# A change to a kernel

A Trainium2 kernel in Tile for eight cores. Each change is traced through the code before it is run; then its result is given, and at the end why.

## The inputs

From the reference program:

~~~python
D_MODEL = 2048
BATCH = 1
SEQ = 256
DEPTH = 2
PLE_DIM = 256
EPS = 1e-6
QBLK = 128
NEG_INF = -1e30
BIG = 1e6
NSA_HEADS = 8
NSA_KV = 2
NSA_GROUP = NSA_HEADS // NSA_KV
NSA_HD = 128
CMP_STRIDE = 16
CMP_LEN = 2 * CMP_STRIDE
SEL_LEN = 64
SEL_TOPK = 16
WIN = 512
N_BRANCH = 3
DIFF_HEADS = 8
DIFF_QK = 64
DIFF_V = 2 * DIFF_QK
A_Q = NSA_HEADS * NSA_HD
A_KV = NSA_KV * NSA_HD
A_GATE = NSA_HEADS * N_BRANCH
B_QK = DIFF_HEADS * 2 * DIFF_QK
B_V = DIFF_HEADS * DIFF_V
ATTN_IN = A_Q + 6 * A_KV + A_GATE + 2 * B_QK + B_V
MIX_OUT = A_Q + B_V
LRU_W = D_MODEL
LRU_BLOCKS = 8
LRU_BW = LRU_W // LRU_BLOCKS
CONV_W = 4
LRU_C = 8.0
D_FF = -(-8 * D_MODEL // (3 * 256)) * 256
N_ATTN = (DEPTH + 1) // 2
N_REC = DEPTH // 2
kernel_name = "hybrid_nsa_diff_rglru_trunk"
~~~

The reference program's inputs, by name, type and shape, before any split over the cores:

~~~text
x: bfloat16 [1, 256, 2048]
p: bfloat16 [2, 1, 256, 256]
g_mix: bfloat16 [2, 2048]
g_ffn: bfloat16 [2, 2048]
g_ple: bfloat16 [2, 2048]
g_final: bfloat16 [2048]
w_in_attn: bfloat16 [1, 2048, 5656]
cmp_pe_k: bfloat16 [1, 32, 128]
cmp_w1_k: bfloat16 [1, 32, 128, 128]
cmp_w2_k: bfloat16 [1, 128, 128]
cmp_pe_v: bfloat16 [1, 32, 128]
cmp_w1_v: bfloat16 [1, 32, 128, 128]
cmp_w2_v: bfloat16 [1, 128, 128]
diff_lq1: bfloat16 [1, 64]
diff_lk1: bfloat16 [1, 64]
diff_lq2: bfloat16 [1, 64]
diff_lk2: bfloat16 [1, 64]
diff_subln: bfloat16 [1, 8, 128]
w_out_attn: bfloat16 [1, 2048, 2048]
w_in_rec: bfloat16 [1, 2048, 4096]
conv_w: bfloat16 [1, 4, 2048]
conv_b: bfloat16 [1, 2048]
lru_wa: bfloat16 [1, 8, 256, 256]
lru_ba: bfloat16 [1, 2048]
lru_wx: bfloat16 [1, 8, 256, 256]
lru_bx: bfloat16 [1, 2048]
lru_lambda: bfloat16 [1, 2048]
w_out_rec: bfloat16 [1, 2048, 2048]
w_ffn_gate: bfloat16 [2, 2048, 5632]
w_ffn_up: bfloat16 [2, 2048, 5632]
w_ffn_down: bfloat16 [2, 5632, 2048]
w_ple_proj: bfloat16 [2, 256, 2048]
w_ple_gate: bfloat16 [2, 2048, 2048]
~~~

## The kernel

This version passes the check below. Parts that the changes do not touch are left out, as marked.

~~~python
import contextlib
import concourse.bass as bass
from concourse import mybir
A8 = ("core_a", "core_b", "hbm")
BF = mybir.dt.bfloat16
HF = mybir.dt.float16
F32 = mybir.dt.float32
I32 = mybir.dt.int32
ACT = mybir.ActivationFunctionType
ALU = mybir.AluOpType
AX = mybir.AxisListType
RG = [list(range(8))]
EPS = 1e-6
NEG = -1e30
def input_shard_spec():
    return {
        "p": (None, None, None, None),
        "g_ffn": (None, A8),
        "g_ple": (None, A8),
        "g_final": (A8,),
        "cmp_pe_k": (None, A8, None),
        "cmp_w1_k": (None, A8, None, None),
# ... lines 23 to 36 left out
        "w_ffn_down": (None, A8, None),
        "w_ple_proj": (None, None, A8),
        "w_ple_gate": (None, None, A8),
    }
def kernel(tc, ins, outs):
    nc = tc.nc
    V, S, PE, GP, SY = nc.vector, nc.scalar, nc.tensor, nc.gpsimd, nc.sync
    es = contextlib.ExitStack()
    with es:
        cst = es.enter_context(tc.sbuf_pool(name="cst", bufs=1))
# ... lines 47 to 51 left out
        def acc():
            return pacc.tile([128, 4, 128], F32, name="acc")
        def small():
            return psm.tile([128, 128], F32, name="small")
        def trp(n, dt=BF):
            return ptr.tile([128, 8, 128], dt, name="trp" if dt == BF else "trh", tag="trp")
        pid_s = SY.partition_id()
        pid_v = V.partition_id()
        grp_v = V.snap(pid_v // 4)
        identf = cst.tile([128, 128], F32, name="identf")
# ... lines 62 to 64 left out
        ident = cst.tile([128, 128], BF, name="ident")
        V.tensor_copy(ident[:], identf[:])
        identh = cst.tile([128, 128], HF, name="identh")
        V.tensor_copy(identh[:], identf[:])
        onesf = cst.tile([128, 128], F32, name="onesf")
        V.memset(onesf[:], 1.0)
        onec = cst.tile([128, 1], BF, name="onec")
        V.memset(onec[:], 1.0 / 2048.0)
        cmask = cst.tile([128, 128], BF, name="cmask")
# ... lines 74 to 76 left out
        kneg = cst.tile([128, 2, 15], BF, name="kneg")
        kval = cst.tile([128, 2, 15], F32, name="kval")
# ... lines 79 to 84 left out
        SYNC = mybir.DependencyInfo(mybir.DependencyClass.Sync, mybir.DependencyReason.DATA)
        def ld(out, in_, ahead=2, after=None):
            d = SY.dma_start(out=out, in_=in_)
            if len(issued) >= ahead:
                tc.add_manual_dep(d.ins, issued[-ahead], SYNC, reason="pace")
            if after is not None:
                tc.add_manual_dep(d.ins, after.ins.name, SYNC, reason="pace")
            issued.append(d.ins.name)
        def kview(ap):
            return ap.rearrange("(k p) f -> p k f", p=128)
        xN = cst.tile([128, 2, 2048], BF, name="xN", tag="xN")
        xv = ins["x"][0].rearrange("(h p) d -> p h d", p=128)
        win = kview(ins["w_in_attn"][0])
        gm = cst.tile([16, 128], BF, name="gm")
        S.dma_start(out=gm[:], in_=ins["g_mix"][0].rearrange("(j p) -> j p", p=128))
        wkvg = cst.tile([128, 16, 256], BF, name="wkvg", tag="wkvg")
        st = cst.tile([64, 128], BF, name="st")
        GP.memset(st[:], 0.0)
        lq = cst.tile([128, 4, 64], BF, name="lq")
        xs = cst.tile([128, 2, 256], BF, name="xs")
        wqq = cst.tile([128, 4, 16, 128], BF, name="wqq", tag="wqq")
        w1 = cst.tile([128, 2, 4, 128], BF, name="w1")
        w2 = cst.tile([128, 2, 128], BF, name="w2")
        wo = [cst.tile([128, 16, 256], BF, name="wo0", tag="wo"), None]
        CW = (256, 448)
        wgu = [cst.tile([128, 16, 2, CW[c]], BF, name=f"wgu{c}") for c in range(2)]
        wd = [cst.tile([128, 6, 512], BF, name=f"wd{b}") for b in range(4)]
        wgt = cst.tile([128, 16, 2, 64], BF, name="wgt")
        wpg = [None, None]
        wpp = [cst.tile([128, 2, 256], BF, name="wpp0"), None]
        wax = cst.tile([128, 2, 2, 256], BF, name="wax")
        pN = cst.tile([128, 2, 2, 256], BF, name="pN")
        for h in range(2):
            ld(xN[:, h, :], xv[:, h, :], 9)
        for b in range(2):
            ld(wkvg[:, 8 * b:8 * b + 8, :], win[:, 8 * b:8 * b + 8, bass.ds(pid_s * 195 + 1024, 256)], 9)
        def stage_rows(r0, n, src, eng):
            eng.dma_start(out=st[r0:r0 + n, :], in_=src)
        OFF = (2584, 3608, 4632, 0)
        def load_q(i, b, after=None, ahead=2):
            ld(wqq[:, i, 8 * b:8 * b + 8], win[:, 8 * b:8 * b + 8, bass.ds(pid_s * 128 + OFF[i], 128)], ahead, after)
        SY.dma_start(out=st[16:18, :], in_=ins["g_mix"][1, bass.ds(pid_s * 256, 256)].rearrange("(j p) -> j p", p=128))
        for i, nm in enumerate(("diff_lq1", "diff_lk1", "diff_lq2", "diff_lk2")):
            SY.dma_start(out=lq[:, i, :], in_=ins[nm][0].partition_broadcast(128))
        for b in range(2):
            load_q(0, b, ahead=99)
        load_q(1, 0, ahead=99)
        for i, s_ in enumerate(("k", "v")):
            SY.dma_start(out=w1[:, i], in_=ins["cmp_w1_" + s_][0].rearrange("l d e -> d l e"))
            SY.dma_start(out=w2[:, i], in_=ins["cmp_w2_" + s_][0])
        stage_rows(45, 4, ins["cmp_pe_k"][0], SY)
        stage_rows(49, 4, ins["cmp_pe_v"][0], SY)
        stage_rows(44, 1, ins["diff_subln"][0], SY)
        stage_rows(18, 4, ins["g_ffn"].rearrange("i (j p) -> (i j) p", p=128), GP)
        stage_rows(22, 4, ins["g_ple"].rearrange("i (j p) -> (i j) p", p=128), GP)
        stage_rows(26, 2, ins["g_final"].rearrange("(j p) -> j p", p=128), GP)
        stage_rows(28, 8, ins["conv_w"][0].rearrange("w (j p) -> (w j) p", p=128), GP)
        for r0, nm in ((36, "conv_b"), (38, "lru_ba"), (40, "lru_bx"), (42, "lru_lambda")):
            stage_rows(r0, 2, ins[nm][0].rearrange("(j p) -> j p", p=128), GP)
        for b in range(4):
            GP.memset(wd[b][0:64, 5, :], 0.0)
        def load_gu(i, c):
            n = 8 - 4 * c
            return [(wgu[c][:, n * b:n * b + n, g, :], kview(ins[nm][i])[:, n * b:n * b + n, 256 * c:256 * c + CW[c]])
                    for b in range(2 + 2 * c) for g, nm in enumerate(("w_ffn_gate", "w_ffn_up"))]
        def load_dn(i):
            dn = ins["w_ffn_down"][i]
            out = [(wd[b][:, 0:5, :], dn[0:640, 512 * b:512 * b + 512].rearrange("(k p) f -> p k f", p=128)) for b in range(4)]
            return out + [(wd[b][64:128, 5, :], dn[640:704, 512 * b:512 * b + 512]) for b in range(4)]
        def load_ple(i):
            wpg[i] = cst.tile([128, 16, 256], BF, name=f"wpg{i}", tag="wpg")
            if i:
                wpp[1] = cst.tile([128, 2, 256], BF, name="wpp1", tag="sel1")
            return [(wpp[i][:], kview(ins["w_ple_proj"][i]))] + [
                (wpg[i][:, 8 * b:8 * b + 8], kview(ins["w_ple_gate"][i])[:, 8 * b:8 * b + 8]) for b in range(2)]
        def load_wo(i):
            if i:
                wo[1] = cst.tile([128, 16, 256], BF, name="wo1", tag="wo")
            src = kview(ins["w_out_rec" if i else "w_out_attn"][0])
            return [(wo[i][:, 8 * b:8 * b + 8], src[:, 8 * b:8 * b + 8]) for b in ((0, 1) if i else (1, 0))]
        class Ev:
            def __init__(self):
                self.t = None
            def set(self):
                self.t = D.t
        class Driver:
            def __init__(self, start):
                self.free = {e: start for e in ("PE", "V", "A", "Q", "D")}
                self.res = {"acc": 5, "trp": 2, "small": 1}
                self.threads, self.n, self.t, self.now = [], 0, start, 0.0
            def spawn(self, gen, pri, t=None):
                self.n += 1
                th = {"r": self.t if t is None else t, "p": pri, "n": self.n, "g": gen, "q": None}
                self.threads.append(th)
                self.fetch(th)
            def fetch(self, th):
                self.t = th["r"]
                try:
                    th["q"] = next(th["g"])
                except StopIteration:
                    self.threads.remove(th)
            def start_of(self, th):
                q = th["q"]
                if isinstance(q, tuple):
                    return max(th["r"], self.free.get(q[0], 0.0))
                if isinstance(q, str):
                    return max(th["r"], self.now) if self.res[q] else None
                if isinstance(q, float):
                    return max(th["r"], q)
                q = q if isinstance(q, list) else [q]
                if any(e.t is None for e in q):
                    return None
                return max([th["r"]] + [e.t for e in q])
            def step(self):
                best = None
                for th in self.threads:
                    t = self.start_of(th)
                    if t is not None and (best is None or (t, th["p"], th["n"]) < best[0]):
                        best = ((t, th["p"], th["n"]), th)
                if best is None:
# ... lines 205 to 209 left out
                if isinstance(q, tuple):
                    self.free[q[0]] = t + q[1]
                    th["r"] = t + q[1] + (0.0 if q[0] == "PE" else 0.13)
                elif isinstance(q, str):
                    self.res[q] -= 1
                self.fetch(th)
            def run(self):
                while self.threads:
                    self.step()
        D = Driver(13.0)
        def free(res):
            D.res[res] += 1
        def v(n):
            return ("V", (64 + n) / 960)
        def a(n):
            return ("A", 0.19 + n / 1200)
        def mms(ops, step=8, cost=0.064):
            for i in range(0, len(ops), step):
                part = ops[i:i + step]
                yield ("PE", cost * len(part))
                for o, l, r, st_, sp in part:
                    PE.matmul(o, l, r, start=st_, stop=sp)
        def gather(dst, src, cols, a2a=False):
            yield ("Q", 0.1)
            s = cc.sems[sem_i[0]]
            sem_i[0] += 1
            if a2a:
                inc = cc.remote_dma_broadcast_einops(dst, src, remote_sem=s, rearrange="R p S f -> S p R f")
            else:
                inc = cc.remote_dma_broadcast_einops(dst, src, remote_sem=s, repeat="R p f -> S p R f")
            cc.wait_inc(s, inc, acquire=[dst])
            start = max(D.t + 0.4, D.free["D"])
            D.free["D"] = start + cols * 0.0057
            e = Ev()
            e.t = D.free["D"] + 1.5
            return e
        def newton(x, h, key):
            y = wk1.tile([128, 1], F32, name=f"nw_y{key}{h}")
            q = wk1.tile([128, 1], F32, name=f"nw_q{key}{h}")
            yield v(1)
            V.tensor_scalar(out=y[:].bitcast(I32), in0=x.bitcast(I32), scalar1=-0.5, scalar2=1597463007.0, op0=ALU.mult, op1=ALU.add)
            for c in (-3.0, -12.0):
                yield v(64)
                V.scalar_tensor_tensor(out=q[:], in0=y[:], scalar=y[:, 0:1], in1=x, op0=ALU.mult, op1=ALU.mult)
                yield v(1)
                V.scalar_tensor_tensor(out=y[:], in0=q[:], scalar=c, in1=y[:], op0=ALU.add, op1=ALU.mult)
            return y
        def newton_now(x):
            y = None
            g = newton(x, 0, "x")
            try:
                while True:
                    next(g)
            except StopIteration as e:
                y = e.value
            return y
        gmp = trp(1)
        PE.transpose(gmp[:, 0, 0:16], gm[:], ident[0:16, 0:16])
        gmc = cst.tile([128, 16], F32, name="gmc")
        V.tensor_copy(gmc[:], gmp[:, 0, 0:16])
        jk = cst.tile([128, 2, 2048], HF, name="jk", tag="wpg")
        ssx = cst.tile([128, 2], F32, name="ssx")
        X1 = [cst.tile([128, 16, 128], HF, name=f"X1{h}", tag=f"X1{h}") for h in range(2)]
        for h in range(2):
            S.activation(jk[:, h, :], xN[:, h, :], ACT.Square, accum_out=ssx[:, h:h + 1])
        def x_norm(h):
            vx = wk.tile([128, 1], F32, name="vx")
            V.tensor_scalar(out=vx[:], in0=ssx[:, h:h + 1], scalar1=1.0 / 2048, scalar2=EPS, op0=ALU.mult, op1=ALU.add)
            y = newton_now(vx[:])
            for b in range(2):
                c = slice(1024 * b, 1024 * b + 1024)
                V.tensor_scalar(out=jk[:, h, c], in0=xN[:, h, c], scalar1=y[:, 0:1], scalar2=0.0625, op0=ALU.mult, op1=ALU.mult)
        def x_trans(h):
            tps = [trp(8, HF) for b in range(2)]
            for b in range(2):
                for k in range(8):
                    kk = b * 8 + k
                    PE.transpose(tps[b][:, k, :], jk[:, h, kk * 128:(kk + 1) * 128], identh[:])
            V.tensor_tensor(out=X1[h][:, 0:8, :], in0=tps[0][:],
                            in1=gmc[:, 0:8].unsqueeze(2).broadcast_to([128, 8, 128]), op=ALU.mult)
            for k in range(3, 8):
                S.activation(X1[h][:, 8 + k, :], tps[1][:, k, :], ACT.Copy, scale=gmc[:, 8 + k:9 + k])
            V.tensor_tensor(out=X1[h][:, 8:11, :], in0=tps[1][:, 0:3, :],
                            in1=gmc[:, 8:11].unsqueeze(2).broadcast_to([128, 3, 128]), op=ALU.mult)
# ... lines 294 to 297 left out
        H = [cst.tile([128, 2, 128], F32, name=f"H{h}") for h in range(2)]
        G = [[cst.tile([128, 8, 256], BF, name=f"G{h}{i}") for i in range(2)] for h in range(2)]
        KV = [cst.tile([128, 8, 195], HF, name=f"KV{h}") for h in range(2)]
        ZR = cst.tile([128, 8, 60], F32, name="ZR")
        SS = [[cst.tile([128, 8, 1], F32, name=f"SS{h}{i}") for i in range(6)] for h in range(2)]
        gi = [1, 1]
        def nextbuf(h):
            gi[h] ^= 1
            return G[h][gi[h]]
        allb = [KV[0], KV[1], ZR] + G[0] + G[1] + SS[0] + SS[1]
        cc = es.enter_context(tc.collective(replica_groups=RG, shared_outs=[t[:] for t in allb], sems=64))
        es.enter_context(tc.manual_schedule())
        sem_i = [0]
        dq = [cst.tile([128, 128], HF, name=f"dq{h}") for h in range(2)]
        qa = [cst.tile([128, 128], HF, name=f"qa{h}") for h in range(2)]
        dk = cst.tile([128, 2, 128], HF, name="dk")
        dv = cst.tile([128, 2, 128], HF, name="dv")
        OS = [cst.tile([128, 2, 128], BF, name=f"OS{h}") for h in range(2)]
        rawT = cst.tile([128, 4, 272], HF, name="rawT")
        sel = [cst.tile([128, 4, 128], HF, name=f"sel{h}") for h in range(2)]
        KT = cst.tile([128, 2, 2, 128], HF, name="KT")
        gg = [cst.tile([128, 3], F32, name=f"gg{h}") for h in range(2)]
        vc = cst.tile([128, 128], HF, name="vc")
        Pc = cst.tile([128, 2, 128], HF, name="Pc")
        HID = [cst.tile([128, 6, 128], BF, name=f"HID{h}") for h in range(2)]
        xsel = cst.tile([128, 2, 2, 15, 4], HF, name="xsel")
        zs = cst.tile([128, 60], F32, name="zs")
        kcT = cst.tile([128, 15], HF, name="kcT")
        col = cst.tile([128, 64], F32, name="col")
        subl = cst.tile([128, 1], F32, name="subl")
        lm = cst.tile([128, 8], F32, name="lm")
# ... lines 329 to 333 left out
        E = {}
        R = {}
        def ev(*key):
            if key not in E:
                E[key] = Ev()
            return E[key]
        kcp = []
        def st_kv():
            for h in range(2):
# ... lines 343 to 347 left out
                kvs = wk1.tile([128, 195], HF, name=f"kvs{h}")
                yield v(195)
                kcp.append(V.tensor_copy(kvs[:], pv[:, 0:195]))
                free("acc")
                E[("kv", h)] = yield from gather(KV[h][:], kvs[:], 195)
                ev("kvsent", h).set()
        def st_small():
            yield 15.0
# ... lines 356 to 361 left out
            free("trp")
            ev("col").set()
            V.tensor_scalar(out=subl[:], in0=col[:, 44:45], scalar1=0.05, scalar2=None, op0=ALU.mult)
            for i in range(2):
                yield ("V", 0.3)
                lj = wk1.tile([128, 64], F32, name="lj")
# ... lines 368 to 373 left out
            V.tensor_scalar(out=lm[:, 5:6], in0=lm[:, 4:5], scalar1=-0.2, scalar2=None, op0=ALU.add)
            ev("lam").set()
        QT = {0: 13.9, 1: 18.8, 3: 22.8, 2: 26.2}
        def st_proj():
            for i in (0, 1, 3, 2):
# ... lines 379 to 381 left out
                for h in range(2):
                    if i == 0 and h == 1:
                        yield 14.3
                    ops = []
                    for k in range(16):
                        l, r = (X1[h][:, k, :], wqq[:, i, k, :]) if i == 2 else (wqq[:, i, k, :], X1[h][:, k, :])
                        ops.append((ps[:, h, :], l, r, k == 0, k == 15))
                    yield from mms(ops, 8, 0.1)
# ... lines 390 to 409 left out
        def st_prep(h):
# ... lines 411 to 425 left out
            gt = wk1.tile([128, 3], F32, name=f"gt{h}")
# ... lines 427 to 441 left out
        def st_cmp():
# ... lines 443 to 458 left out
            z = cst.tile([128, 2, 15], F32, name="z")
            zt = cst.tile([128, 2, 15], F32, name="zt")
# ... lines 461 to 472 left out
            gz = cst.tile([128, 2, 15], HF, name="gz")
# ... lines 474 to 502 left out
        def st_diff(h):
            nk = 128 * (h + 1)
            mx = wk1.tile([128, 2], F32, name=f"mxd{h}")
            sm = wk1.tile([128, 2], F32, name=f"smd{h}")
            P = wk1.tile([128, 2, 128 * (h + 1)], HF, name=f"Pd{h}", tag=f"gs{h}")
            yield [ev("q", 0, h)] + [ev("q", 1, kt) for kt in range(h + 1)]
            done = [Ev(), Ev()]
            for c in range(2):
                D.spawn(scores(h, c, lambda c: dq[h][64 * c:64 * c + 64, :], lambda c, kt: dk[64 * c:64 * c + 64, kt, :],
                               P, mx, sm, done[c]), 4 + h)
            yield done + [ev("lam")]
            rc = wk1.tile([128, 2], F32, name=f"rcd{h}")
            yield v(2)
# ... lines 516 to 528 left out
            PT = wk1.tile([128, 2, 128], HF, name=f"PTd{h}", tag=f"dg{h}")
            yield v(128)
            V.tensor_copy(PT[:, 0:h + 1, :], tp[:, 0:h + 1, :])
            free("trp")
            yield [ev("q", 2, kt) for kt in range(h + 1)]
            yield "acc"
            ps = acc()
            yield from mms([(ps[:, 0, :], PT[:, kt, :], dv[:, kt, :], kt == 0, kt == h) for kt in range(h + 1)])
            oj = wk1.tile([128, 128], F32, name=f"oj{h}", tag=f"ts{h}")
            so = wk1.tile([128, 1], F32, name=f"so{h}")
# ... lines 539 to 543 left out
            ob = wk1.tile([128, 128], BF, name=f"ob{h}")
# ... lines 545 to 554 left out
            E[("od", h)] = yield from gather(G[h][1][:, :, 128:256], OS[h][:, 1, :], 128)
            ev("odsent", h).set()
        def st_nsa(h):
            nk = 128 * (h + 1)
            mx = wk1.tile([128, 3], F32, name=f"mxn{h}")
            sm = wk1.tile([128, 3], F32, name=f"smn{h}")
            P = wk1.tile([128, 2, 128 * (h + 1)], HF, name=f"Pn{h}", tag=f"th{h}")
            yield [ev("q", 3, h)] + [ev("KT", kt) for kt in range(h + 1)]
            done = [Ev(), Ev()]
            for c in range(2):
                D.spawn(scores(h, c, lambda c: qa[h][:], lambda c, kt: KT[:, c, kt, :], P, mx, sm, done[c]), 2 + h)
            yield done + [ev("gg", h)]
            rc = wk1.tile([128, 3], F32, name=f"rcn{h}")
            yield v(2)
# ... lines 569 to 582 left out
            PT = wk1.tile([128, 5, 128], HF, name=f"PTn{h}")
            yield v(256)
            V.tensor_copy(PT[:, 0:n, :], tp[:, 0:n, :])
            free("trp")
            yield ev("kcT")
            yield "small"
            yield ("PE", 0.1)
# ... lines 590 to 594 left out
            sc = wk1.tile([128, 15], F32, name=f"sc{h}")
# ... lines 596 to 612 left out
            free("trp")
            yield ev("vc")
            yield "acc"
            yield ("PE", 0.11 * (n + 1))
# ... lines 617 to 626 left out
            E[("on", h)] = yield from gather(G[h][1][:, :, 0:128], OS[h][:, 0, :], 128)
            ev("onsent", h).set()
        D.free["PE"] = 11.5
        D.spawn(st_kv(), 0, 11.0)
        while len(kcp) < 2:
            D.step()
        load_q(1, 1, after=kcp[0], ahead=99)
        load_q(3, 0, after=kcp[1], ahead=99)
        load_q(3, 1, ahead=99)
        load_q(2, 0)
        load_q(2, 1)
        SY.dma_start(out=xs[:], in_=xv[:, :, bass.ds(pid_s * 256, 256)])
        for o, i_ in load_wo(0) + load_gu(0, 0) + load_gu(0, 1):
            ld(o, i_)
        SY.dma_start(out=pN[:], in_=ins["p"][:, 0].rearrange("i (h p) d -> p i h d", p=128))
        l0 = load_ple(0)
        SY.dma_start(out=l0[0][0], in_=l0[0][1])
        for n_, (o, i_) in enumerate(load_dn(0)):
            if n_ < 4:
                ld(o, i_)
            else:
                SY.dma_start(out=o, in_=i_)
        for o, i_ in l0[1:]:
            ld(o, i_)
        def load_rec():
            wir_ = cst.tile([128, 16, 2, 256], BF, name="wir", tag="wqq")
            R["wir"] = wir_
            wrv = kview(ins["w_in_rec"][0])
            for g in range(2):
                for b in range(2):
                    ld(wir_[:, 8 * b:8 * b + 8, g, :], wrv[:, 8 * b:8 * b + 8, bass.ds(pid_s * 256 + 2048 * g, 256)])
            SY.dma_start(out=wax[:, 0], in_=kview(ins["lru_wa"][0, 0]))
            SY.dma_start(out=wax[:, 1], in_=kview(ins["lru_wx"][0, 0]))
        D.spawn(st_proj(), 3)
        D.spawn(st_small(), 2)
        for h in range(2):
            D.spawn(st_prep(h), 0)
            D.spawn(st_diff(h), 4 + h)
            D.spawn(st_nsa(h), 2 + h)
        D.spawn(st_cmp(), 1)
        pend = []
        def pump(n, after):
            for _ in range(min(n, len(pend))):
                o, i_ = pend.pop(0)
                ld(o, i_, 99, after)
        pT = {}
        PP = [[cst.tile([128, 2, 128], BF, name=f"PP{i}{h}") for h in range(2)] for i in range(2)]
        lt = cst.tile([128, 12], F32, name="lt")
        hb = cst.tile([128, 4], F32, name="hb")
        ssi = [0, 0]
        counts = {}
        def once_both(key, fn):
            counts[key] = counts.get(key, 0) + 1
            if counts[key] == 2:
                fn()
        def run_now(gen):
            for _ in gen:
                pass
        def publish(h, gcol, pub, pri, final=False, pre=None):
            buf = nextbuf(h)
            pub["buf"] = buf
            hg = wk1.tile([128, 2, 128], BF, name=f"hg{h}")
            for j in range(2):
                yield from pre(j)
                if j == 1:
                    D.spawn(norm(h, pub, final), pri)
                yield v(128)
                V.tensor_scalar(out=hg[:, j, :], in0=H[h][:, j, :], scalar1=col[:, gcol + j:gcol + j + 1], scalar2=None, op0=ALU.mult)
                if final:
                    if j == 0:
                        hn = wk1.tile([128, 2, 128], BF, name=f"hn{h}", tag=f"us{h}")
                    yield "trp"
                    yield ("PE", 0.11)
                    tp = trp(1)
                    PE.transpose(tp[:, 0, :], hg[:, j, :], ident[:])
                    yield v(128)
                    V.tensor_copy(hn[:, j, :], tp[:, 0, :])
                    free("trp")
                    e = yield from gather(buf[:, :, j * 128:(j + 1) * 128], hn[:, j, :], 128)
                else:
                    e = yield from gather(buf[:, :, j * 128:(j + 1) * 128], hg[:, j, :], 128)
                pub[j].t = e.t
        def add_acc(h, j, ps):
            yield v(128)
            V.tensor_tensor(out=H[h][:, j, :], in0=H[h][:, j, :], in1=ps[:, 0, :], op=ALU.add)
            free("acc")
        def norm(h, pub, final):
            sq = wk1.tile([128, 2, 128], BF, name=f"sq{h}")
# ... lines 715 to 719 left out
            for j in range(2):
                PE.matmul(ps[:, 0:1], sq[:, j, :], onec[:], start=(j == 0), stop=(j == 1))
            ssend = wk1.tile([128, 1], F32, name=f"ssend{h}")
            yield v(1)
            fed = V.tensor_scalar(out=ssend[:], in0=ps[:, 0:1], scalar1=EPS / 8, scalar2=None, op0=ALU.add)
            free("small")
            sb = SS[h][ssi[h]]
            ssi[h] += 1
            e = yield from gather(sb[:], ssend[:], 2)
            pump(3, fed)
            yield e
            vx = wk1.tile([128, 1], F32, name=f"vx{h}")
            yield v(8)
            V.reduce_sum(vx[:], sb[:].rearrange("p r o -> p (r o)"), axis=AX.X)
            y = yield from newton(vx[:], h, "n")
            if final:
                pub["y"] = y
            else:
                dg = wk1.tile([128, 128], F32, name=f"dg{h}")
# ... lines 739 to 744 left out
                rb = wk1.tile([128, 128], F32, name=f"rb{h}")
# ... lines 746 to 750 left out
        def newpub():
            return {0: Ev(), 1: Ev(), "rbe": Ev()}
        def normed_mms(out, w, buf, j, last):
            return [(out, w(2 * r + j), buf[:, r, j * 128:(j + 1) * 128], j == 0 and r == 0, last and r == 7) for r in range(8)]
        def out_proj0(h, pub, pri):
            yield ev("odsent", h)
            yield E[("od", h)]
            yield "acc"
            yield "acc"
            pj = [acc() for j in range(2)]
            for jj in (1, 0):
                yield ev("odsent" if jj else "onsent", h)
                yield E[("od" if jj else "on", h)]
                for j in range(2):
                    yield from mms([(pj[j][:, 0, :], wo[0][:, jj * 8 + r, j * 128:(j + 1) * 128],
                                     G[h][1][:, r, jj * 128:(jj + 1) * 128], r == 0 and jj == 1, r == 7 and jj == 0) for r in range(8)])
            once_both("wo", lambda: pend.extend(load_wo(1)))
            yield from publish(h, 18, pub, pri, pre=lambda j: add_acc(h, j, pj[j]))
        def dense(h, pub, w, ps, q, pri):
            for j in range(2):
                if j == 0 or True:
                    yield pub[j]
                yield from mms(normed_mms(ps[:, q, :], w, pub["buf"], j, j == 1))
        def gu(t, g):
            if t is None:
                return lambda k: wgt[:, k].rearrange("p g f -> p (g f)")
            if t < 2:
                return lambda k: wgu[0][:, k, g, t * 128:t * 128 + 128]
            return lambda k: wgu[1][:, k, g, t * 128 - 256:t * 128 - 128]
        def act_pair(h, t0, ps, pub, done):
            yield pub["rbe"]
            rb = pub["rb"]
            rbb = rb[:].unsqueeze(1).broadcast_to([128, 2, 128])
            gs = wk1.tile([128, 2, 128], F32, name=f"gs{h}")
            th = wk1.tile([128, 2, 128], F32, name=f"th{h}")
            us = wk1.tile([128, 2, 128], BF, name=f"us{h}")
            sl = wk1.tile([128, 2, 128], BF, name=f"sl{h}")
            yield v(256)
            V.tensor_tensor(out=gs[:], in0=ps[:, 0:2, :], in1=rbb, op=ALU.mult)
            yield v(256)
            V.scalar_tensor_tensor(out=us[:], in0=ps[:, 2:4, :], scalar=0.5, in1=rbb, op0=ALU.mult, op1=ALU.mult)
            free("acc")
            yield a(256)
            S.activation(th[:], gs[:], ACT.Tanh, scale=0.5)
            yield v(256)
            V.scalar_tensor_tensor(out=sl[:], in0=th[:], scalar=1.0, in1=gs[:], op0=ALU.add, op1=ALU.mult)
            yield v(128)
            V.tensor_tensor(out=HID[h][:, t0:t0 + 2, :], in0=us[:], in1=sl[:], op=ALU.mult)
            done.set()
        def act_4a(h, pa, pub, done):
            yield pub["rbe"]
            rb = pub["rb"]
            gs = wk1.tile([128, 128], F32, name=f"gs4{h}")
            th = wk1.tile([128, 128], F32, name=f"th4{h}")
            sl = wk1.tile([128, 128], BF, name=f"sl4{h}")
            ts = wk1.tile([128, 128], F32, name=f"ts{h}")
            tl = wk1.tile([128, 128], F32, name=f"tl{h}")
# ... lines 808 to 826 left out
        def act_4b(h, pb, pub, dep, done):
            yield [dep, pub["rbe"]]
            us = wk1.tile([128, 128], BF, name=f"us4{h}")
            yield v(128)
            V.scalar_tensor_tensor(out=us[:], in0=pb[:, 0, :], scalar=0.5, in1=pub["rb"][:], op0=ALU.mult, op1=ALU.mult)
            free("acc")
            yield v(96)
            V.tensor_tensor(out=HID[h][:, 4, :], in0=us[:], in1=pub["sl4"][:], op=ALU.mult)
            done.set()
        evs = []
        def evac(dst, src, b, done):
            if b in (1, 2):
                yield a(512)
                evs.append(S.copy(dst, src))
            else:
                yield v(512)
                evs.append(V.tensor_copy(dst, src))
            free("acc")
            done.set()
        def ffn(h, i, pub, pri, nxt):
            yield pub[0]
            done = [Ev() for _ in range(4)]
            for g0 in range(2):
                if i == 0:
                    yield [41.5, 56.0][g0]
                yield "acc"
                ps = acc()
                for q, (t, g) in enumerate(((0, 0), (1, 0), (0, 1), (1, 1))):
                    yield from dense(h, pub, gu(2 * g0 + t, g), ps, q, pri)
                D.spawn(act_pair(h, 2 * g0, ps, pub, done[g0]), pri - 1)
                if i == 0 and g0 == 0:
                    once_both("gu0", lambda: pend.extend(load_gu(1, 0)))
            if h == 0:
                yield v(1100)
                V.tensor_copy(wgt[:], wgu[1][:, :, :, 384:448])
            yield "acc"
            pa = acc()
            yield from dense(h, pub, gu(4, 0), pa, 0, pri)
            yield from dense(h, pub, gu(None, None), pa, 1, pri)
            D.spawn(act_4a(h, pa, pub, done[2]), pri - 1)
            yield "acc"
            pb = acc()
            yield from dense(h, pub, gu(4, 1), pb, 0, pri)
            D.spawn(act_4b(h, pb, pub, done[2], done[3]), pri - 1)
            if i == 0:
                once_both("gu1", lambda: pend.extend(load_gu(1, 1)))
            yield done
            snd = cst.tile([128, 2, 8, 128], BF, name="snd", tag=f"X1{h}")
            ab = nextbuf(h)
            got = []
            for j in range(2):
                sent = [Ev(), Ev()]
                for b in range(2):
                    yield "acc"
                    ps = acc()
                    ops = []
                    for m in range(4):
                        s_ = 4 * b + m
                        for k in range(6):
                            c0 = (2 * s_ + j) * 128
                            ops.append((ps[:, m, :], wd[c0 // 512][:, k, c0 % 512:c0 % 512 + 128], HID[h][:, k, :], k == 0, k == 5))
                    if i == 0 and j == 0:
                        yield [64.0, 69.0][b]
                    yield from mms(ops)
                    D.spawn(evac(snd[:, j, 4 * b:4 * b + 4, :].rearrange("p s f -> p (s f)"),
                                 ps[:].rearrange("p a b -> p (a b)"), 2 * j + b, sent[b]), 0)
                if j == 0:
                    D.spawn(sender(h, ab, snd, j, sent, got), 0)
                else:
                    if i == 0:
                        once_both("dn", lambda: pend.extend(load_dn(1)))
                    yield sent
                    e = yield from gather(ab[:, :, 128:256], snd[:, 1], 128, True)
                    got.append(e)
                    pump(2, evs[-1])
            def summed(j):
                yield got[j]
                yield "acc"
                ps = acc()
                yield from mms([(ps[:, 0, :], ident[:], ab[:, r, j * 128:(j + 1) * 128], r == 0, r == 7) for r in range(8)])
                yield from add_acc(h, j, ps)
            pub = newpub()
            yield from publish(h, 22 + 2 * i, pub, h, pre=summed)
            yield pub[0]
# ... lines 911 to 913 left out
            for j in range(2):
                yield from dense(h, pub, (lambda j: lambda k: ww[:, k, j * 128:(j + 1) * 128])(j), ps, j, h)
            if i == 0:
                once_both("ple", load_ple1)
            yield pub["rbe"]
            zz = wk1.tile([128, 2, 128], F32, name=f"zz{h}", tag=f"gs{h}")
# ... lines 920 to 923 left out
            S.activation(zz[:], zz[:], ACT.Tanh, scale=0.5)
            yield ev("PP", i, h)
            yield v(256)
            V.scalar_tensor_tensor(out=zz[:], in0=zz[:], scalar=1.0, in1=PP[i][h][:], op0=ALU.add, op1=ALU.mult)
            def gated(j):
                yield v(128)
                V.tensor_tensor(out=H[h][:, j, :], in0=H[h][:, j, :], in1=zz[:, j, :], op=ALU.add)
            nxt.append(gated)
        def sender(h, ab, snd, j, sent, got):
            yield sent
            e = yield from gather(ab[:, :, 0:128], snd[:, 0], 128, True)
            got.append(e)
        def load_ple1():
            pend.extend(load_ple(1))
            D.spawn(ple_proj(1), 8, D.t + 30.0)
        def ple_proj(i):
            if i == 0:
                yield 60.0
            if i == 0:
                for l in range(2):
                    yield "trp"
                    yield ("PE", 0.4)
                    tp = trp(4)
                    for h in range(2):
                        for d in range(2):
                            PE.transpose(tp[:, d * 2 + h, :], pN[:, l, h, d * 128:(d + 1) * 128], ident[:])
                    pT[l] = cst.tile([128, 2, 2, 128], BF, name=f"pT{l}")
                    yield v(512)
                    V.tensor_copy(pT[l][:].rearrange("p d h t -> p (d h) t"), tp[:, 0:4, :])
                    free("trp")
                dcv = cst.tile([128, 8, 128], HF, name="dcv", tag="pN")
                R["dcv"] = dcv
                for q in range(8):
                    yield ("Q", 0.35)
                    GP.tensor_scalar(out=dcv[:, q, :], in0=identh[:], scalar1=col[:, 28 + q:29 + q], scalar2=None, op0=ALU.mult)
            for h in range(2):
                yield "acc"
                ps = acc()
                yield from mms([(ps[:, j, :], wpp[i][:, d, j * 128:(j + 1) * 128], pT[i][:, d, h, :], d == 0, d == 1)
                                for j in range(2) for d in range(2)])
                yield a(256)
                S.activation(PP[i][h][:], ps[:, 0:2, :], ACT.Copy, scale=0.5)
                free("acc")
                ev("PP", i, h).set()
        def rec_consts():
            yield [ev("col"), ev("kcT")]
            yield 48.0
            yield ("V", 0.1)
            R["xb"] = cst.tile([128, 2, 260], HF, name="xb", tag="rawT")
            R["hs"] = cst.tile([128, 2, 256], F32, name="hs", tag="w1")
            V.memset(R["xb"][:, :, 0:3], 0.0)
            yield a(2)
            S.activation(lt[:, 0:2], col[:, 42:44], ACT.Abs)
            yield a(2)
            S.activation(lt[:, 2:4], lt[:, 0:2], ACT.Exp, scale=-1.0)
            yield v(2)
            V.tensor_scalar(out=lt[:, 2:4], in0=lt[:, 2:4], scalar1=1.0, scalar2=None, op0=ALU.add)
            yield ("A", 2.8)
            S.activation(lt[:, 4:6], lt[:, 2:4], ACT.Ln)
            S.activation(lt[:, 0:2], lt[:, 2:4], ACT.Exp)
            yield v(2)
            V.tensor_scalar(out=lt[:, 6:8], in0=col[:, 42:44], scalar1=-1.0, scalar2=0.0, op0=ALU.mult, op1=ALU.max)
            yield v(2)
            V.tensor_tensor(out=lt[:, 4:6], in0=lt[:, 4:6], in1=lt[:, 6:8], op=ALU.add)
            yield v(2)
            V.tensor_scalar(out=lt[:, 8:10], in0=lt[:, 4:6], scalar1=-4.0, scalar2=None, op0=ALU.mult)
            yield v(2)
            V.tensor_scalar(out=lt[:, 10:12], in0=lt[:, 4:6], scalar1=4.0, scalar2=None, op0=ALU.mult)
            yield v(2)
            V.tensor_scalar(out=hb[:], in0=col[:, 38:42], scalar1=0.5, scalar2=None, op0=ALU.mult)
        def rec(h, pub):
            wir = R["wir"]
            xb, hs = R["xb"], R["hs"]
            t0 = 128 * h
            blk = lambda g, j: (lambda k: wir[:, k, g, j * 128:(j + 1) * 128])
            yield pub[0]
            yield "acc"
# ... lines 1001 to 1003 left out
            gdone = Ev()
            D.spawn(gelu(h, pub, blk, gdone), h)
            yield pub["rbe"]
            rbb = pub["rb"][:].unsqueeze(1).broadcast_to([128, 2, 128])
            yield v(256)
            V.tensor_tensor(out=xb[:, :, 3 + t0:131 + t0], in0=px[:, 0:2, :], in1=rbb, op=ALU.mult)
            free("acc")
            ev("xb", h).set()
            tmp = cst.tile([128, 5, 2, 128], F32, name="tmp", tag="xN" if h == 0 else "wkvg")
            xc, aa, a2 = (tmp[:, i] for i in range(3))
            th = tmp[:, 3:5].rearrange("p a b c -> p (a b) c")
            xcb = wk1.tile([128, 2, 128], BF, name=f"xcb{h}")
            if h == 1:
                yield ev("xb", 0)
            yield "acc"
            pc = acc()
            dcv = R["dcv"]
            for j in range(2):
                yield from mms([(pc[:, j, :], dcv[:, 2 * w + j, :], xb[:, j, t0 + w:t0 + w + 128], w == 0, w == 3) for w in range(4)])
            for j in range(2):
                yield a(128)
                S.activation(xcb[:, j, :], pc[:, j, :], ACT.Identity, bias=col[:, 36 + j:37 + j])
            D.spawn(conv_out(xc, pc), 6)
            yield "acc"
            gp = acc()
# ... lines 1029 to 1053 left out
            ro = wk1.tile([128, 2, 128], BF, name=f"ro{h}", tag=f"sl{h}")
            buf = nextbuf(h)
            es_ = []
            if h == 1:
                yield ev("hs", 0)
            for j in range(2):
                init = 0.0 if h == 0 else hs[:, j, t0 - 1:t0]
                yield v(240)
                V.tensor_tensor_scan(hs[:, j, t0:t0 + 128], aa[:, j, :], xc[:, j, :], init, ALU.mult, ALU.add)
                yield v(128)
                fed = V.scalar_tensor_tensor(out=ro[:, j, :], in0=hs[:, j, t0:t0 + 128], scalar=0.5, in1=R[("yb", h)][:, j, :], op0=ALU.mult, op1=ALU.mult)
                e = yield from gather(buf[:, :, j * 128:(j + 1) * 128], ro[:, j, :], 128)
                es_.append(e)
            pump(3, fed)
            ev("hs", h).set()
            return buf, es_
        def conv_out(xc, pc):
            for j in range(2):
                yield v(128)
                V.tensor_scalar(out=xc[:, j, :], in0=pc[:, j, :], scalar1=col[:, 36 + j:37 + j], scalar2=None, op0=ALU.add)
            free("acc")
        def gelu(h, pub, blk, done):
            yield "acc"
# ... lines 1077 to 1080 left out
            yb = wk1.tile([128, 2, 128], F32, name=f"yb{h}", tag=f"th{h}")
            gl = wk1.tile([128, 2, 128], F32, name=f"gl{h}", tag=f"gs{h}")
# ... lines 1083 to 1097 left out
        def out_proj1(h, buf, es_, pub, pri):
            yield es_[0]
            yield "acc"
            yield "acc"
            pj = [acc() for j in range(2)]
            for jj in range(2):
                yield es_[jj]
                for j in range(2):
                    yield from mms([(pj[j][:, 0, :], wo[1][:, 2 * r + jj, j * 128:(j + 1) * 128],
                                     buf[:, r, jj * 128:(jj + 1) * 128], r == 0 and jj == 0, r == 7 and jj == 1) for r in range(8)])
            yield from publish(h, 20, pub, pri, pre=lambda j: add_acc(h, j, pj[j]))
        def main(h):
            yield 27.0
            yield "trp"
            yield ("PE", 0.25)
            tp = trp(2)
            for j in range(2):
                PE.transpose(tp[:, j, :], xs[:, h, j * 128:(j + 1) * 128], ident[:])
            yield v(256)
            V.tensor_copy(H[h][:], tp[:, 0:2, :])
            free("trp")
            pub = newpub()
            yield from out_proj0(h, pub, h)
            e = Ev()
            nxt = []
            D.spawn(wrap(ffn(h, 0, pub, 6 + h, nxt), e), 6 + h)
            yield e
            pub = newpub()
            yield from publish(h, 16, pub, h, pre=nxt[0])
            buf, es_ = yield from rec(h, pub)
            pub = newpub()
            yield from out_proj1(h, buf, es_, pub, h)
            e = Ev()
            nxt = []
            D.spawn(wrap(ffn(h, 1, pub, 6 + h, nxt), e), 6 + h)
            yield e
            pub = newpub()
            yield from publish(h, 26, pub, h, True, pre=nxt[0])
            yield [pub[0], pub[1], pub["rbe"]]
            fo = cst.tile([128, 2048], BF, name="fo", tag=f"X1{h}")
            src = pub["buf"][:].rearrange("p r f -> p (r f)")
            ov = outs[0][0].rearrange("(h p) d -> p h d", p=128)
            for q in range(2):
                c = slice(1024 * q, 1024 * q + 1024)
                yield ("V", 0.4)
                V.tensor_scalar(out=fo[:, c], in0=src[:, c], scalar1=pub["y"][:, 0:1], scalar2=0.0625, op0=ALU.mult, op1=ALU.mult)
                (SY if q == 0 else S).dma_start(out=ov[:, h, c], in_=fo[:, c])
        def wrap(gen, e):
            yield from gen
            e.set()
        D.spawn(rec_consts(), 9)
        D.spawn(ple_proj(0), 8)
        for h in range(2):
            D.spawn(main(h), h)
        D.run()
~~~

## The check

Each version is built for the chip and then run in the instruction-level simulator with its race detector on. The run must end, and the outputs must be finite and agree with the reference within bounds. A version can fail by a data race, a semaphore race, a deadlock, NaN or inf, wrong values, a read of memory that it has not written, or a refusal by the build. The simulator fills memory that was never written with NaN and refuses most reads of bytes that still belong to an earlier tile. Tile gives a tile its slot at its first write; tiles of one tag take their slots in the order in which the code first writes them, while other ready work may be reordered; a deadlock over slots is found when the kernel is built.

## Change 1, to the kernel above

~~~diff
--- before.py
+++ after.py
@@ -234,8 +234,10 @@
             s = cc.sems[sem_i[0]]
             sem_i[0] += 1
             if a2a:
+                print("GATHER", round(D.t, 2), dst.name if hasattr(dst,'name') else str(dst)[:60])
                 inc = cc.remote_dma_broadcast_einops(dst, src, remote_sem=s, rearrange="R p S f -> S p R f")
             else:
+                print("GATHER", round(D.t, 2), dst.name if hasattr(dst,'name') else str(dst)[:60])
                 inc = cc.remote_dma_broadcast_einops(dst, src, remote_sem=s, repeat="R p f -> S p R f")
             cc.wait_inc(s, inc, acquire=[dst])
             start = max(D.t + 0.4, D.free["D"])
@@ -668,13 +670,17 @@
         def pump(n, after):
             for _ in range(min(n, len(pend))):
                 o, i_ = pend.pop(0)
-                ld(o, i_, 99, after)
+                ld(o, i_, 2, after)
         pT = {}
         PP = [[cst.tile([128, 2, 128], BF, name=f"PP{i}{h}") for h in range(2)] for i in range(2)]
         lt = cst.tile([128, 12], F32, name="lt")
         hb = cst.tile([128, 4], F32, name="hb")
         ssi = [0, 0]
+        PUMP = [0, 0, 6, 6, 8, 10, 8, 99, 0, 0]
         counts = {}
+        def halved(part):
+            return [(o[:, q], i_[:, q]) for o, i_ in part
+                    for q in ((slice(0, o.shape[1] // 2), slice(o.shape[1] // 2, o.shape[1])) if len(o.shape) > 2 and o.shape[1] > 2 else (slice(None),))]
         def once_both(key, fn):
             counts[key] = counts.get(key, 0) + 1
             if counts[key] == 2:
@@ -726,7 +732,8 @@
             sb = SS[h][ssi[h]]
             ssi[h] += 1
             e = yield from gather(sb[:], ssend[:], 2)
-            pump(3, fed)
+            if not final:
+                pump(PUMP.pop(0), fed)
             yield e
             vx = wk1.tile([128, 1], F32, name=f"vx{h}")
             yield v(8)
@@ -764,7 +771,7 @@
                 for j in range(2):
                     yield from mms([(pj[j][:, 0, :], wo[0][:, jj * 8 + r, j * 128:(j + 1) * 128],
                                      G[h][1][:, r, jj * 128:(jj + 1) * 128], r == 0 and jj == 1, r == 7 and jj == 0) for r in range(8)])
-            once_both("wo", lambda: pend.extend(load_wo(1)))
+            once_both("wo", lambda: pend.extend(halved(load_wo(1))))
             yield from publish(h, 18, pub, pri, pre=lambda j: add_acc(h, j, pj[j]))
         def dense(h, pub, w, ps, q, pri):
             for j in range(2):
@@ -855,7 +862,7 @@
                     yield from dense(h, pub, gu(2 * g0 + t, g), ps, q, pri)
                 D.spawn(act_pair(h, 2 * g0, ps, pub, done[g0]), pri - 1)
                 if i == 0 and g0 == 0:
-                    once_both("gu0", lambda: pend.extend(load_gu(1, 0)))
+                    once_both("gu0", lambda: pend.extend(halved(load_gu(1, 0))))
             if h == 0:
                 yield v(1100)
                 V.tensor_copy(wgt[:], wgu[1][:, :, :, 384:448])
@@ -869,7 +876,7 @@
             yield from dense(h, pub, gu(4, 1), pb, 0, pri)
             D.spawn(act_4b(h, pb, pub, done[2], done[3]), pri - 1)
             if i == 0:
-                once_both("gu1", lambda: pend.extend(load_gu(1, 1)))
+                once_both("gu1", lambda: pend.extend(halved(load_gu(1, 1))))
             yield done
             snd = cst.tile([128, 2, 8, 128], BF, name="snd", tag=f"X1{h}")
             ab = nextbuf(h)
@@ -894,11 +901,10 @@
                     D.spawn(sender(h, ab, snd, j, sent, got), 0)
                 else:
                     if i == 0:
-                        once_both("dn", lambda: pend.extend(load_dn(1)))
+                        once_both("dn", lambda: pend.extend(halved(load_dn(1))))
                     yield sent
                     e = yield from gather(ab[:, :, 128:256], snd[:, 1], 128, True)
                     got.append(e)
-                    pump(2, evs[-1])
             def summed(j):
                 yield got[j]
                 yield "acc"
@@ -934,11 +940,11 @@
             e = yield from gather(ab[:, :, 0:128], snd[:, 0], 128, True)
             got.append(e)
         def load_ple1():
-            pend.extend(load_ple(1))
-            D.spawn(ple_proj(1), 8, D.t + 30.0)
+            pend.extend(halved(load_ple(1)))
+            D.spawn(ple_proj(1), 2, D.t + 20.0)
         def ple_proj(i):
             if i == 0:
-                yield 60.0
+                yield 57.0
             if i == 0:
                 for l in range(2):
                     yield "trp"
@@ -1064,7 +1070,6 @@
                 fed = V.scalar_tensor_tensor(out=ro[:, j, :], in0=hs[:, j, t0:t0 + 128], scalar=0.5, in1=R[("yb", h)][:, j, :], op0=ALU.mult, op1=ALU.mult)
                 e = yield from gather(buf[:, :, j * 128:(j + 1) * 128], ro[:, j, :], 128)
                 es_.append(e)
-            pump(3, fed)
             ev("hs", h).set()
             return buf, es_
         def conv_out(xc, pc):
@@ -1146,7 +1151,7 @@
             yield from gen
             e.set()
         D.spawn(rec_consts(), 9)
-        D.spawn(ple_proj(0), 8)
+        D.spawn(ple_proj(0), 2)
         for h in range(2):
             D.spawn(main(h), h)
         D.run()
~~~

### Trace

1. The diff, hunk by hunk.
 - `gather`: a `print` before each broadcast. No buffer, semaphore or increment changes; `sem_i` advances as before.
 - `pump`: `ahead` goes from 99 to 2, so each pumped load gets a Sync dependency on the load two earlier in `issued`.
 - `PUMP = [0, 0, 6, 6, 8, 10, 8, 99, 0, 0]` and `halved`, which splits dim 1 of a load.
 - `norm`: `pump(3, fed)` becomes `if not final: pump(PUMP.pop(0), fed)`.
 - `wo`, `gu0`, `gu1`, `dn` and `load_ple1` now extend `pend` with halved lists. Tiles: `wo1`, `wgu0`, `wgu1`, `wd`, `wpp1` (tag `sel1`), `wpg1` (tag `wpg`).
 - The pumps in `ffn` and `rec` are removed.
 - `ple_proj(1)` is spawned at `D.t + 20.0`, priority 2, instead of 30.0 and 8. `ple_proj(0)` waits for 57.0 and gets priority 2.

2. The print. `dst.name if hasattr(dst,'name') else str(dst)[:60]` reads Python attributes only. It emits no instruction, so the send, its increment and `cc.wait_inc` are unchanged.

3. Can `PUMP.pop(0)` run out? Non-final publishes per half are `out_proj0`, ffn layer 0, `publish(h, 16`, `out_proj1` and ffn layer 1, five in all. Two halves give ten pops for ten entries, and the final norms are skipped. This closes.

4. Does `halved` preserve the bytes?
 - `wo`: two pieces [128,8,256] become 4 of [128,4,256].
 - `gu0`: n=8 gives 4 pieces, then 8. `gu1`: n=4 gives 8 pieces, then 16 with two k rows each.
 - `dn`: four [128,5,512] pieces split 2 and 3, giving 8. Four 2-D [64,512] pieces keep `slice(None)`, giving 4. Total 12.
 - `ple`: `wpp` has `shape[1] == 2`, so it stays 1. Two `wpg` pieces give 4. Total 5.
 The same `q` slices source and destination, and the two slices tile dim 1. Total 4+8+16+12+5 = 45 loads, with nothing skipped.

5. Can the pacing deadlock? A pumped load waits on an earlier name in `issued`, and `after` is the already traced `fed`. Overwrites of `wgu`, `wd` or a tag slot wait for readers traced earlier. Every edge points backwards in trace order, so the SY queue forms no cycle.

6. Which load leaves at which norm? The cumulative pumps are 0, 0, 6, 12, 20, 30, 38, then everything. `pend` in order is wo 1-4, gu0 5-12, gu1 13-28, dn 29-40, `wpp1` 41, `wpg1` 42-45. The min with `len(pend)` can only reduce a count.
 - `wo1` and gu0 are out by the fourth norm, before `out_proj1(0)`, which needs h=0's third norm and its `rec`.
 - gu1 is out by the sixth norm, normally h=1's `publish(h, 16`. h=0 must still go through `rec` and `out_proj1` before its second `V.tensor_copy(wgt[:], ...)`.
 - The last two dn pieces leave at the eighth norm. h=0 must first trace ten dense blocks of 16 matmuls, about 10 us at 0.064 each, so they plausibly precede its down projection.

7. Item 41 needs more care. `wpp[1]` is created in `load_ple(1)`, but its only write is `ld(o, i_, 2, after)` when `pump` pops it. Through the seventh norm 38 items leave, so `wpp1` is written only at the eighth, h=1's norm after `out_proj1`. The reader is `mms([(ps[:, j, :], wpp[i][:, d, ...` in `ple_proj(1)`. No event connects them: that thread yields only `"acc"` and then PE time. Does its start at T+20 come after the eighth norm's pump, with T the time of `load_ple1`?

8. Clock for h=1 from T, where T is the end of its layer-0 gate matmuls.
 - The `rbe` wait and the zz operations (a `v(256)` costs 0.33 plus 0.13, the tanh about 0.53) take about 3 us.
 - `publish(h, 16`: two pre steps, two `hg` steps and `norm` reach the `ssend` gather near T+5. That gather costs 0.4 + 2·0.0057 + 1.5, about 1.9. The reduce and five Newton steps take about 1.3, and the partly omitted `dg`/`rb` part under 1. `rbe` is near T+9.
 - `rec`: xb 0.46, conv 0.5, two ACT passes 0.86 and the gate matmuls about 0.5 give T+11.3. The gate arithmetic is left out and not counted exactly; several chained wide operations put the scan near T+13 to T+15.5.
 - Scan 0.38, product 0.33 and Q 0.23 per j, twice, add nearly 2 us. The last gather adds 0.4 + 128·0.0057 + 1.5 = 2.63, so `es_[1]` is near T+17.5 to T+20.
 - The last 16 matmuls of `out_proj1` add 1 us. Then come add, `hg`, gather and the second add, about 1.2 us, before `norm` is spawned. Squares, matmul and `ssend` add about 1 us before `gather` returns and `pump(99)` runs.
 The pump falls near T+21 to T+23.

9. Could contention delay the reader past that? `ple_proj(1)` becomes ready at T+20 and needs one of five `acc`. h=0's `ffn` holds some, but its priority is 6 against 2 here, and `step` picks the earliest start first. PE chunks last about 0.5 us. Contention also delays h=1's chain, so it does not reliably help.

10. The old order for comparison. With 25 unsplit loads, `wpp1` was item 23. Pumps of 3 at norms and in `rec` plus 2 in `ffn` brought it out around h=0's `out_proj1` norm or h=1's `rec`, while the reader waited for T+30. The edit moves the write to the last useful norm and the read ten microseconds earlier.

11. What would an early read meet? Tile derives dependencies from trace order, so the later DMA would be ordered after the matmul, not before it. `wpp1` shares tag `sel1` with `sel[1]` and has no written bytes of its own, so the matmul would read a tile nobody has written.

12. The other moves. `ple_proj(0)` at 57.0 reads `wpp[0]`, `pN` and `col`; `pN` and `wpp[0]` have their DMAs traced before `D.run()`, and `col` is written in `st_small`, a thread of the early phase. This closes.

13. Weighing. Counts, shapes, pacing and semaphores hold. The open fault is `wpp[1]` read by `ple_proj(1)` at T+20 while its only load waits for the eighth pump, estimated at T+21 or later. The omitted gate lines leave a few microseconds of doubt. The forecast is a read of unwritten memory.

Verdict before the run: it reads memory that it has not written, or goes out of bounds (chance of passing: 36 in 100).

### Result

The version read memory that it had not written, or went out of bounds.

~~~text
concourse.bass_interp.WorkerFailure: Worker process crashed during simulation: 1 (exit code 1), 3 (exit code 1), 4 (exit code 1), 5 (exit code 1), 6 (exit code 1), 7 (exit code 1), 8 (exit code 1)
Worker 1 raised RuntimeError: Attempt to read data for sbuf tensor wpp1_1979 (id: 219) accessed memory that's potentially conflicting with
- sel1_313 (line 319, id: 76)
(The other workers' errors are in this exception's `raised`, and on stderr.)
~~~

## Trying a fix

Steps 7 and 11 found it: `wpp1_1979` is read while `sel1_313` still owns tag `sel1`. Its load must be traced before `ple_proj(1)` is spawned, so `load_ple1` issues it directly. Raising the seventh pump to 10 gives `wd`'s last two pieces the same protection against h=0's down projection.

~~~diff
--- before.py
+++ after.py
@@ -677,5 +677,5 @@
         hb = cst.tile([128, 4], F32, name="hb")
         ssi = [0, 0]
-        PUMP = [0, 0, 6, 6, 8, 10, 8, 99, 0, 0]
+        PUMP = [0, 0, 6, 6, 8, 10, 10, 99, 0, 0]
         counts = {}
         def halved(part):
@@ -941,5 +941,7 @@
             got.append(e)
         def load_ple1():
-            pend.extend(halved(load_ple(1)))
+            l1 = load_ple(1)
+            ld(l1[0][0], l1[0][1])
+            pend.extend(halved(l1[1:]))
             D.spawn(ple_proj(1), 2, D.t + 20.0)
         def ple_proj(i):
~~~

The DMA into `wpp1` is now traced before its reader exists, whatever the clock says. The uses of `sel[1]` likely precede it, since the attention sends are complete. The cumulative pumps become 30 after six norms and 40 after seven, exactly `wo`, gu0, gu1 and dn; the four `wpg1` pieces leave at the eighth. No SBUF is added. The remaining risk is a late load or a slot wait in left-out code that the first fault hid. Chance of passing: 85 in 100.

The patched version passed the check.

The run confirms that `wpp1` is loaded in time; the patched version was not run on a chip. The load now precedes its reader's spawn, which cures the fault but gives up holding that load behind a norm's `fed`. "Must be traced before `ple_proj(1)` is spawned" is too strong: before its matmul suffices. "The same protection" is false for `wd`: its pieces move one norm earlier, and no event makes h=0's `out_proj1` norm the seventh. The run does not show that this hunk was needed; an event set in `pump` and awaited by the readers would hold the order.

## Why change 1 failed

The rule that decides the case comes from the check's text: the simulator refuses most reads of bytes that still belong to an earlier tile. Tracing order decides whether the tile's first write precedes the read. Here the driver's modelled times produce that order, and nothing holds it when a delay or a pump count changes. Before the change too, the 30.0 delay and an earlier place in the queue, not an event, kept the reader behind the load.

The values would be wrong on a chip too (not run): with no load traced before it, the matmul multiplies by leftover bytes.

The trace in hindsight. Step 7 decided it. The result settles the doubt of steps 8 and 9 over which came first.

Two numbers are false. Step 8, "Scan 0.38": `v(240)` is 304/960 = 0.317, plus 0.13 gives 0.45, so the two j take 2.01 us, not under 2. Step 6, "ten dense blocks of 16 matmuls, about 10 us": the layer has 8 + 2 + 1 = 11 `dense` calls, 176 matmuls, 11.3 us.

Step 8's clock rested partly on left-out gate and `dg` lines and was an estimate. Step 6's dn order stayed only plausible: the failing run stopped on `wpp1`. The patched version releases all 40 loads through dn by the seventh norm, so its pass does not show whether 38 would have been enough.

To carry over. When a change re-times a reader or lengthens a queue of deferred loads, number the queue, find the pump that writes the last piece the reader needs of each tile, and check that the reader is traced after it. An event, or a write traced before the reader's spawn, keeps that order when the modelled times move; a delay alone does not.
